# A change to a kernel

A Trainium2 kernel in Tile for eight cores. Each change is traced through the code before it is run; then its result is given, and at the end why.

## The inputs

From the reference program:

~~~python
D_MODEL = 1024
BATCH = 1
SEQ = 512
DEPTH = 1
MIX_WIDTH = D_MODEL
ATT_WIDTH = MIX_WIDTH // 2
ATT_HEAD_DIM = 64
ATT_HEADS = ATT_WIDTH // ATT_HEAD_DIM
ROT_DIM = ATT_HEAD_DIM // 4
ROPE_THETA = 500000.0
MOBA_BLOCK = 256
MOBA_TOPK = 3
Q_CHUNK = 128
MLSTM_WIDTH = MIX_WIDTH - ATT_WIDTH
MLSTM_HEADS = 4
MLSTM_HEAD_DIM = MLSTM_WIDTH // MLSTM_HEADS
MLSTM_CHUNK = 64
CONV_WIDTH = 4
NORM_EPS = 1e-6
IN_SPLITS = (ATT_WIDTH,) * 4 + (MLSTM_WIDTH,) * 5 + (MLSTM_HEADS,) * 2
kernel_name = 'hybrid_moba_mlstm_block'
_drawn_inputs = setup_float32
def setup_float32(seed: int = 0) -> dict:
    key = jax.random.key(0)
    ks = jax.random.split(key, 12)
    f32 = jnp.float32
    nrm = lambda k, shape: jax.random.normal(k, shape, f32)
    in_cols = sum(IN_SPLITS)
    return {
        'x': nrm(ks[0], (BATCH, SEQ, D_MODEL)),
        'pre_norm_g': 1.0 + 0.05 * nrm(ks[1], (DEPTH, D_MODEL)),
        'w_in': nrm(ks[2], (DEPTH, D_MODEL, in_cols)) * D_MODEL ** -0.5,
        'mlstm_i_bias': 0.1 * nrm(ks[3], (DEPTH, MLSTM_HEADS)),
        'mlstm_f_bias': jnp.linspace(3.0, 6.0, MLSTM_HEADS, dtype=f32)[None, :] + 0.01 * nrm(ks[4], (DEPTH, MLSTM_HEADS)),
        'conv_w': nrm(ks[5], (DEPTH, CONV_WIDTH, 2 * MLSTM_WIDTH)) * CONV_WIDTH ** -0.5,
        'conv_b': 0.01 * nrm(ks[6], (DEPTH, 2 * MLSTM_WIDTH)),
        'attn_out_g': 1.0 + 0.05 * nrm(ks[7], (DEPTH, ATT_WIDTH)),
        'mlstm_out_g': 1.0 + 0.05 * nrm(ks[8], (DEPTH, MLSTM_WIDTH)),
        'w_out': nrm(ks[9], (DEPTH, MIX_WIDTH, D_MODEL)) * MIX_WIDTH ** -0.5,
        'post_norm_g': 1.0 + 0.05 * nrm(ks[10], (DEPTH, D_MODEL)),
    }
def setup_float32(seed=0):
    import zlib
    import numpy as np
    out = dict(_drawn_inputs(seed))
    spreads = {}
    factors = {'mlstm_i_bias': 200.0, 'conv_b': 8.0, 'mlstm_out_g': 12.237, 'attn_out_g': 3.435}
    for name, (base, spread) in spreads.items():
        noise = np.random.default_rng([zlib.crc32(name.encode()), seed]).standard_normal(out[name].shape)
        drawn = base * np.exp(spread * noise) if base else spread * noise
        out[name] = jnp.asarray(drawn.astype(out[name].dtype))
    for name, factor in factors.items():
        out[name] = (out[name] * factor).astype(out[name].dtype)
    return out
def setup_inputs():
    return {k: jnp.asarray(v).astype(jnp.bfloat16) for k, v in setup_float32(0).items()}
~~~

## The kernel

This version passes the check below. Lines that stand in the diff are not repeated here, as marked.

~~~python
import numpy as np
import concourse.bass as bass
from concourse import mybir
F32 = mybir.dt.float32
BF = mybir.dt.bfloat16
A = mybir.AluOpType
AF = mybir.ActivationFunctionType
X = mybir.AxisListType.X
EPS = 1e-6
BIG = 1e30
def input_shard_spec():
    return {}
def _rope_tables():
    import ml_dtypes
    half = 8
    inv = np.power(np.float32(500000.0), -np.arange(half, dtype=np.float32) * np.float32(2.0 / 16))
    ang = np.arange(512, dtype=np.float32)[:, None] * inv[None, :]
    cos, sin = np.cos(ang).T, np.sin(ang).T
    c = np.ones((128, 512), np.float32)
    s = np.zeros((128, 512), np.float32)
    r = np.zeros((128, 128), np.float32)
    for h in range(2):
        o = 64 * h
        c[o : o + 8] = cos
        c[o + 8 : o + 16] = cos
        s[o : o + 8] = sin
        s[o + 8 : o + 16] = sin
        for i in range(8):
            r[o + 8 + i, o + i] = -1.0
            r[o + i, o + 8 + i] = 1.0
    return np.concatenate([c, s, r], axis=1).astype(ml_dtypes.bfloat16)
def kernel(tc, ins, outs):
    nc = tc.nc
    x = ins["x"][0]
# ... lines 35 to 50 stand in the diff
        wv = w_in.rearrange("(k p) c -> p k c", p=128)
# ... lines 52 to 66 stand in the diff
        with nc.allow_non_contiguous_dma(reason="gate columns"):
            nc.sync.dma_start(out=wt[:, :, 640:641], in_=wv[:, :, bass.ds(4608 + j4, 1)])
            nc.sync.dma_start(out=wt[:, :, 641:642], in_=wv[:, :, bass.ds(4612 + j4, 1)])
# ... lines 70 to 344 stand in the diff
            mlstm_arm()
        with tc.collective(replica_groups=[list(range(8))], shared_outs=[recv[:]], sems=1) as cc:
# ... lines 347 to 383 stand in the diff
            cc.remote_dma_broadcast_einops(every[:], mine[:], remote_sem=rsem, repeat="R p f -> S p R f")
            cc.wait_inc(rsem, 16, acquire=[every[:]])
        ov = out.rearrange("(r t) (h c) -> h t r c", r=8, h=2)
        for h in range(2):
            nc.sync.dma_start(out=ov[h], in_=every[64 * h : 64 * h + 64, :, :])
~~~

## The check

Each version is built for the chip and then run in the instruction-level simulator with its race detector on. The run must end, and the outputs must be finite and agree with the reference within bounds. A version can fail by a data race, a semaphore race, a deadlock, NaN or inf, wrong values, a read of memory that it has not written, or a refusal by the build. The simulator fills memory that was never written with NaN and refuses most reads of bytes that still belong to an earlier tile. Tile gives a tile its slot at its first write; tiles of one tag take their slots in the order in which the code first writes them, while other ready work may be reordered; a deadlock over slots is found when the kernel is built. The race detector takes semaphore waits and drains, with what follows from them, as order. Queue order serves between TensorE's matmuls and transposes, except in the row-tile case below; on another engine it does not order a compute instruction's write after an earlier compute instruction's read, whatever the distance. It also counts as data races, when nothing orders them, two engines on one PSUM bank and 32-partition quadrant, reads included; two matmuls from different row tiles of one tiling mode into one bank and quadrant; and two Pool instructions in which different Q7 cores both read or both write the same 16 partitions, the cores being counted from each operand's start partition. A wait on an engine's compute instruction covers its earlier compute instructions. Most reads of SBUF or PSUM bytes last written under another tensor's name are refused, padding included.

## Change 1, to the kernel above

~~~diff
--- before.py
+++ after.py
@@ -35,16 +35,18 @@
     w_in = ins["w_in"][0]
     w_out = ins["w_out"][0]
     out = outs[0][0]
-    pid = nc.partition_id()
-    j4 = pid % 4
-    base = pid * 128 + (pid // 4) * 1536
+    g = nc.gpsimd
+    V = nc.vector
+    S = nc.scalar
+    T = nc.tensor
     from contextlib import ExitStack
     with ExitStack() as es:
         P = es.enter_context(tc.sbuf_pool(name="main", bufs=1))
-        cnt = [0]
-        def sb(shape, dt=F32, name=None):
-            cnt[0] += 1
-            return P.tile(shape, dt, name=name or f"t{cnt[0]}")
+        PS = es.enter_context(tc.psum_pool(name="psum", bufs=1))
+        def sb(shape, dt, name):
+            return P.tile(shape, dt, name=name)
+        def bank(i, shape, dt=F32):
+            return PS.tile(shape, dt, name=f"b{i}")
         xt = sb([128, 4, 1024], BF, "xt")
         xv = x.rearrange("(t p) d -> p t d", p=128)
         wt = sb([128, 8, 642], BF, "wt")
@@ -52,15 +54,34 @@
         rope = sb([128, 1152], BF, "rope")
         ropeD = nc.inline_tensor(_rope_tables(), name="rope_tab")
         wo = sb([128, 8, 1024], BF, "wo")
-        pb = sb([128, 24], BF, "pb")
-        pf = sb([128, 24], F32, "pf")
+        prg = sb([8, 128], BF, "prg")
+        prm = sb([12, 128], BF, "prm")
+        pbias = sb([128, 2], BF, "pbias")
+        pfg = sb([128, 8], F32, "pfg")
+        pf = sb([128, 12], F32, "pf")
         gB = sb([128, 512], BF, "gB")
         xres = sb([128, 512], BF, "xres")
-        def ldw(g, pos):
-            nc.sync.dma_start(out=wt[:, :, pos * 128 : pos * 128 + 128], in_=wv[:, :, bass.ds(base + 512 * g, 128)])
-        nc.gpsimd.dma_start(out=pb[:, 0:8], in_=ins["pre_norm_g"][0].rearrange("(k p) -> p k", p=128))
-        for t in range(2):
-            nc.sync.dma_start(out=xt[:, t, :], in_=xv[:, t, :])
+        nc.sync.dma_start(out=xt[:, 0, :], in_=xv[:, 0, :])
+        nc.sync.dma_start(out=xt[:, 1, :], in_=xv[:, 1, :])
+        nc.sync.dma_start(out=prg[:], in_=ins["pre_norm_g"][0].rearrange("(k p) -> k p", p=128))
+        warm = sb([128, 512], BF, "warm")
+        V.memset(warm[:], 0.0)
+        onet = sb([128, 1], F32, "onet")
+        epst = sb([128, 1], F32, "epst")
+        tmp1 = sb([128, 1], F32, "tmp1")
+        V.memset(onet[:], 1.0)
+        V.memset(epst[:], EPS)
+        S.activation(tmp1[:], onet[:], AF.Ln)
+        idf = sb([128, 128], F32, "idf")
+        idb = sb([128, 128], BF, "idb")
+        g.memset(idf[:], 0.0)
+        g.affine_select(out=idf[:], in_=idf[:], compare_op=A.not_equal, fill=1.0, base=0, pattern=[[-1, 128]], channel_multiplier=1)
+        V.tensor_copy(idb[:], idf[:])
+        pid = nc.partition_id()
+        j4 = pid % 4
+        base = pid * 128 + (pid // 4) * 1536
+        def ldw(gi, pos):
+            nc.sync.dma_start(out=wt[:, :, pos * 128 : pos * 128 + 128], in_=wv[:, :, bass.ds(base + 512 * gi, 128)])
         ldw(2, 4)
         for t in range(2, 4):
             nc.sync.dma_start(out=xt[:, t, :], in_=xv[:, t, :])
@@ -70,275 +91,302 @@
         ldw(1, 1)
         ldw(0, 0)
         ldw(3, 2)
+        nc.sync.dma_start(out=rope[:], in_=ropeD[:, :])
         ldw(4, 3)
+        row = lambda ap: ap.rearrange("(o p) -> o p", o=1)
+        g.dma_start(out=prm[0:1, :], in_=row(ins["attn_out_g"][0, bass.ds(j4 * 128, 128)]))
+        g.dma_start(out=prm[1:2, :], in_=row(ins["mlstm_out_g"][0, bass.ds(j4 * 128, 128)]))
+        cw = ins["conv_w"][0]
+        g.dma_start(out=prm[2:6, :], in_=cw[:, bass.ds(j4 * 128, 128)])
+        g.dma_start(out=prm[6:7, :], in_=row(ins["conv_b"][0, bass.ds(j4 * 128, 128)]))
+        g.dma_start(out=prm[7:11, :], in_=cw[:, bass.ds(j4 * 128 + 512, 128)])
+        g.dma_start(out=prm[11:12, :], in_=row(ins["conv_b"][0, bass.ds(j4 * 128 + 512, 128)]))
         with nc.allow_non_contiguous_dma(reason="small params"):
-            pcol = lambda ap: ap.rearrange("(p o) -> p o", o=1)
-            nc.gpsimd.dma_start(out=pb[:, 8:9], in_=pcol(ins["attn_out_g"][0, bass.ds(j4 * 128, 128)]))
-            nc.gpsimd.dma_start(out=pb[:, 9:10], in_=pcol(ins["mlstm_out_g"][0, bass.ds(j4 * 128, 128)]))
-            cw = ins["conv_w"][0].rearrange("j c -> c j")
-            nc.gpsimd.dma_start(out=pb[:, 10:14], in_=cw[bass.ds(j4 * 128, 128), :])
-            nc.gpsimd.dma_start(out=pb[:, 14:18], in_=cw[bass.ds(j4 * 128 + 512, 128), :])
-            nc.gpsimd.dma_start(out=pb[:, 18:19], in_=pcol(ins["conv_b"][0, bass.ds(j4 * 128, 128)]))
-            nc.gpsimd.dma_start(out=pb[:, 19:20], in_=pcol(ins["conv_b"][0, bass.ds(j4 * 128 + 512, 128)]))
-            nc.gpsimd.dma_start(out=pb[:, 20:21], in_=ins["mlstm_i_bias"][0, bass.ds(j4, 1)].partition_broadcast(128))
-            nc.gpsimd.dma_start(out=pb[:, 21:22], in_=ins["mlstm_f_bias"][0, bass.ds(j4, 1)].partition_broadcast(128))
-        nc.sync.dma_start(out=rope[:], in_=ropeD[:, :])
+            g.dma_start(out=pbias[:, 0:1], in_=ins["mlstm_i_bias"][0, bass.ds(j4, 1)].partition_broadcast(128))
+            g.dma_start(out=pbias[:, 1:2], in_=ins["mlstm_f_bias"][0, bass.ds(j4, 1)].partition_broadcast(128))
         wov = w_out.rearrange("(k p) c -> p k c", p=128)
         for q in range(4):
             nc.sync.dma_start(out=wo[:, 2 * q : 2 * q + 2, :], in_=wov[:, 2 * q : 2 * q + 2, :])
         for h in range(2):
             nc.sync.dma_start(out=gB[64 * h : 64 * h + 64, :], in_=ins["post_norm_g"][0, 512 * h : 512 * h + 512].partition_broadcast(64))
             nc.sync.dma_start(out=xres[64 * h : 64 * h + 64, :], in_=x[bass.ds(pid * 64, 64), 512 * h : 512 * h + 512])
-        idf = sb([128, 128], F32, "idf")
-        idb = sb([128, 128], BF, "idb")
-        U = sb([128, 128], F32, "U")
-        tri = sb([128, 128], F32, "tri")
-        msk = sb([128, 512], F32, "msk")
         onesf = sb([128, 128], F32, "onesf")
         L = sb([128, 128], F32, "L")
-        zero = sb([128, 1], F32, "zero")
-        epst = sb([128, 1], F32, "epst")
-        onet = sb([128, 1], F32, "onet")
-        mhalf = sb([128, 4], F32, "mhalf")
-        g = nc.gpsimd
-        g.memset(mhalf[:], -0.5)
-        g.memset(zero[:], 0.0)
-        g.memset(epst[:], EPS)
-        g.memset(onet[:], 1.0)
-        g.memset(idf[:], 0.0)
-        g.affine_select(out=idf[:], in_=idf[:], compare_op=A.not_equal, fill=1.0, base=0, pattern=[[-1, 128]], channel_multiplier=1)
-        nc.vector.tensor_copy(idb[:], idf[:])
-        g.tensor_copy(pf[:, 0:8], pb[:, 0:8])
-        g.memset(onesf[:], 1.0)
-        g.affine_select(out=U[:], in_=onesf[:], compare_op=A.is_ge, fill=0.0, base=0, pattern=[[1, 128]], channel_multiplier=-1)
-        g.memset(tri[:], BIG)
-        g.affine_select(out=tri[:], in_=tri[:], compare_op=A.is_gt, fill=0.0, base=0, pattern=[[-1, 128]], channel_multiplier=1)
-        g.memset(msk[:], 0.0)
-        g.affine_select(out=msk[:, 384:512], in_=msk[:, 384:512], compare_op=A.is_ge, fill=-BIG, base=0, pattern=[[-1, 128]], channel_multiplier=1)
-        g.tensor_copy(pf[:, 8:22], pb[:, 8:22])
         send = sb([128, 8, 66], BF, "send")
         recv = sb([128, 8, 66], BF, "recv")
-        g.memset(send[:].bitcast(F32), 0.0)
+        def dummies(bk, n):
+            wp = bank(bk, [128, 512])
+            for _ in range(n):
+                T.matmul(wp[:], warm[:, 0:128], warm[:], start=True, stop=True)
+        dummies(7, 9)
         hT = sb([128, 8, 512], BF, "hT")
-        ss = sb([128, 4], F32, "ss")
-        ms = sb([128, 4], F32, "ms")
+        ssA = sb([128, 4], F32, "ssA")
+        ssB = sb([128, 4], F32, "ssB")
+        lnv = sb([128, 4], F32, "lnv")
         rstd = sb([128, 4], F32, "rstd")
-        xs = sb([128, 4, 1024], BF, "xs")
-        junk = sb([128, 1024], BF, "junk")
-        junk2 = sb([128, 1024], BF, "junk2")
-        with tc.psum_pool(name="pst", bufs=2) as pst:
-            for hf in range(2):
-                tp = pst.tile([128, 8, 256], BF, name="tp")
-                for t in (2 * hf, 2 * hf + 1):
-                    if t % 2 == 0:
-                        nc.scalar.activation(junk[:], xt[:, t, :], AF.Square, accum_out=ss[:, t : t + 1])
-                    else:
-                        nc.vector.tensor_tensor_reduce(junk2[:], xt[:, t, :], xt[:, t, :], 1.0, 0.0, A.mult, A.add, ss[:, t : t + 1])
-                    nc.vector.tensor_scalar(ms[:, t : t + 1], ss[:, t : t + 1], 1.0 / 1024, EPS, A.mult, A.add)
-                    g.tensor_tensor(rstd[:, t : t + 1], ms[:, t : t + 1], mhalf[:, 0:1], A.pow)
-                    nc.vector.tensor_scalar(xs[:, t, :], xt[:, t, :], rstd[:, t : t + 1], None, A.mult)
-                    for k in range(8):
-                        nc.tensor.transpose(tp[:, k, (t % 2) * 128 : (t % 2) * 128 + 128], xs[:, t, k * 128 : k * 128 + 128], idb[:])
+        dgx = sb([128, 4, 128], BF, "dgx")
+        junk = sb([128, 512], BF, "junk")
+        junk2 = sb([128, 512], BF, "junk2")
+        vps = []
+        for hf in range(2):
+            tp = [bank((6, 7, 2, 3)[q] if hf else q, [128, 2, 256]) for q in range(4)]
+            for t in (2 * hf, 2 * hf + 1):
+                c = slice(t, t + 1)
+                S.activation(junk[:], xt[:, t, 0:512], AF.Square, accum_out=ssA[:, c])
+                V.tensor_tensor_reduce(junk2[:], xt[:, t, 512:1024], xt[:, t, 512:1024], 1.0 / 1024, EPS, A.mult, A.add, ssB[:, c])
+                S.activation(lnv[:, c], ssA[:, c], AF.Ln, scale=1.0 / 1024, bias=ssB[:, c])
+                S.activation(rstd[:, c], lnv[:, c], AF.Exp, scale=-0.5)
+                V.tensor_scalar(dgx[:, t, :], idb[:], rstd[:, c], None, A.mult)
+                if t == 0:
+                    pgp = bank(5, [128, 8], BF)
+                    T.transpose(pgp[:], prg[:], idb[0:8, 0:8])
+                    V.tensor_copy(pfg[:], pgp[:])
                 for k in range(8):
-                    o = hT[:, k, 256 * hf : 256 * hf + 256]
-                    if k % 2 == 0:
-                        nc.scalar.activation(o, tp[:, k, :], AF.Copy, scale=pf[:, k : k + 1])
-                    else:
-                        nc.vector.tensor_scalar(o, tp[:, k, :], pf[:, k : k + 1], None, A.mult)
+                    T.matmul(tp[k // 2][:, k % 2, (t % 2) * 128 : (t % 2) * 128 + 128], xt[:, t, k * 128 : k * 128 + 128], dgx[:, t, :], start=True, stop=True)
+            for k in range(8):
+                o = hT[:, k, 256 * hf : 256 * hf + 256]
+                if k // 2 % 2 == 0:
+                    S.activation(o, tp[k // 2][:, k % 2, :], AF.Copy, scale=pfg[:, k : k + 1])
+                else:
+                    V.tensor_scalar(o, tp[k // 2][:, k % 2, :], pfg[:, k : k + 1], None, A.mult)
+            vp = bank(4 + hf, [128, 2, 130])
+            for t2 in range(2):
+                t = 2 * hf + t2
+                for k in range(8):
+                    T.matmul(vp[:, t2, :], hT[:, k, t * 128 : t * 128 + 128], wt[:, k, 512:642], start=k == 0, stop=k == 7)
+            vps.append(vp)
+        pfp = bank(0, [128, 12], BF)
+        T.transpose(pfp[:], prm[:], idb[0:12, 0:12])
+        V.tensor_copy(pf[:], pfp[:])
         def proj_T(ps, pos):
             for k in range(8):
-                nc.tensor.matmul(ps, wt[:, k, pos * 128 : pos * 128 + 128], hT[:, k, :], start=k == 0, stop=k == 7)
+                T.matmul(ps, wt[:, k, pos * 128 : pos * 128 + 128], hT[:, k, :], start=k == 0, stop=k == 7)
         def attn_arm():
-            with tc.sbuf_pool(name="attn", bufs=1) as ap, tc.psum_pool(name="aps", bufs=1) as pp, tc.psum_pool(name="aps2", bufs=2) as pp2:
+            with tc.sbuf_pool(name="attn", bufs=1) as ap:
+                msk = ap.tile([128, 512], F32, name="msk")
+                g.memset(msk[:], 0.0)
+                g.affine_select(out=msk[:, 384:512], in_=msk[:, 384:512], compare_op=A.is_ge, fill=-BIG, base=0, pattern=[[-1, 128]], channel_multiplier=1)
+                S.activation(tmp1[:], onet[:], AF.Tanh)
+                vS = ap.tile([128, 4, 128], BF, name="vS")
+                for hf in range(2):
+                    S.activation(vS[:, 2 * hf : 2 * hf + 2, :], vps[hf][:, :, 0:128], AF.Copy)
                 qk = []
                 for w in range(2):
                     pos = 1 - w
-                    ps = pp2.tile([128, 512], F32, name="big")
+                    ps = bank(2 * w, [128, 512])
                     proj_T(ps[:], pos)
                     qb = ap.tile([128, 512], BF, name=f"qb{pos}")
-                    nc.scalar.activation(qb[:], ps[:], AF.Copy, scale=0.125 if pos == 0 else 1.0)
-                    rp = pp2.tile([128, 512], F32, name="big")
-                    nc.tensor.matmul(rp[:], rope[:, 1024:1152], qb[:], start=True, stop=True)
+                    S.activation(qb[:], ps[:], AF.Copy, scale=0.125 if pos == 0 else 1.0)
+                    rp = bank(2 * w + 1, [128, 512])
+                    T.matmul(rp[:], rope[:, 1024:1152], qb[:], start=True, stop=True)
                     t2 = ap.tile([128, 512], BF, name=f"t2{pos}")
-                    nc.vector.tensor_tensor(t2[:], rp[:], rope[:, 512:1024], A.mult)
+                    V.tensor_tensor(t2[:], rp[:], rope[:, 512:1024], A.mult)
                     t1 = ap.tile([128, 512], BF, name=f"t1{pos}")
-                    nc.vector.tensor_tensor(t1[:], qb[:], rope[:, 0:512], A.mult)
+                    V.tensor_tensor(t1[:], qb[:], rope[:, 0:512], A.mult)
                     qr = ap.tile([128, 512], BF, name=f"qr{pos}")
-                    nc.vector.tensor_tensor(qr[:], t1[:], t2[:], A.add)
+                    V.tensor_tensor(qr[:], t1[:], t2[:], A.add)
                     qk.append(qr)
                 kr, qr = qk
-                vS = ap.tile([128, 4, 128], BF, name="vS")
-                vps = pp2.tile([128, 4, 128], F32, name="big")
-                for t in range(4):
-                    for k in range(8):
-                        nc.tensor.matmul(vps[:, t, :], hT[:, k, t * 128 : t * 128 + 128], wt[:, k, 512:640], start=k == 0, stop=k == 7)
-                nc.scalar.activation(vS[:], vps[:], AF.Copy)
-                zps = pp.tile([128, 512], F32, name="zps")
+                zps = bank(5, [128, 512])
                 proj_T(zps[:], 2)
                 thz = ap.tile([128, 512], F32, name="thz")
                 gz = ap.tile([128, 512], F32, name="gz")
-                nc.scalar.activation(thz[:], zps[:], AF.Tanh, scale=0.5)
-                nc.vector.scalar_tensor_tensor(gz[:], thz[:], 1.0, zps[:], A.add, A.mult)
+                S.activation(thz[:], zps[:], AF.Tanh, scale=0.5)
+                V.scalar_tensor_tensor(gz[:], thz[:], 1.0, zps[:], A.add, A.mult)
                 nm = ap.tile([128, 4, 2], F32, name="nm")
                 l = ap.tile([128, 4, 2], F32, name="l")
                 rl = ap.tile([128, 4, 2], F32, name="rl")
                 O = ap.tile([128, 4, 128], BF, name="O")
                 ssq = ap.tile([128, 4], F32, name="ssq")
                 oj = ap.tile([128, 128], F32, name="oj")
-                tps = pp.tile([128, 512], BF, name="tps")
-                for i in (3, 2, 1, 0):
+                ops = bank(4, [128, 4, 128])
+                for n_it, i in enumerate((3, 2, 1, 0)):
                     n = 128 * (i + 1)
-                    ops = pp.tile([128, 128], F32, name="ops")
                     for h in range(2):
                         sl = slice(64 * h, 64 * h + 64)
-                        sps = pp2.tile([128, 512], F32, name="big")
-                        nc.tensor.matmul(sps[:, 0:n], qr[sl, i * 128 : i * 128 + 128], kr[sl, 0:n], start=True, stop=True)
-                        sm = ap.tile([128, 512], F32, name=f"sm{h}")
-                        nc.vector.tensor_tensor_reduce(sm[:, 0:n], sps[:, 0:n], msk[:, 512 - n : 512], -1.0, 3.0e38, A.add, A.min, nm[:, i, h : h + 1])
-                        p = ap.tile([128, 512], BF, name=f"p{h}")
-                        nc.scalar.activation(p[:, 0:n], sm[:, 0:n], AF.Exp, scale=-1.0, bias=nm[:, i, h : h + 1], accum_out=l[:, i, h : h + 1])
-                        nc.vector.reciprocal(rl[:, i, h : h + 1], l[:, i, h : h + 1])
-                        ptp = pp2.tile([128, 4, 128], BF, name="ptp")
+                        sps = bank((2 * n_it + h) % 4, [128, 512])
+                        T.matmul(sps[:, 0:n], qr[sl, i * 128 : i * 128 + 128], kr[sl, 0:n], start=True, stop=True)
+                        sm = ap.tile([128, 512], F32, name=f"sm{n_it % 2}{h}")
+                        V.tensor_tensor_reduce(sm[:, 0:n], sps[:, 0:n], msk[:, 512 - n : 512], -1.0, 3.0e38, A.add, A.min, nm[:, i, h : h + 1])
+                        p = ap.tile([128, 512], BF, name=f"p{n_it % 2}{h}")
+                        S.activation(p[:, 0:n], sm[:, 0:n], AF.Exp, scale=-1.0, bias=nm[:, i, h : h + 1], accum_out=l[:, i, h : h + 1])
+                        V.reciprocal(rl[:, i, h : h + 1], l[:, i, h : h + 1])
+                        ptp = bank(6 + h, [128, 4, 128], BF)
                         for jb in range(i + 1):
-                            nc.tensor.transpose(ptp[:, jb, :], p[:, jb * 128 : jb * 128 + 128], idb[:])
-                        pT = ap.tile([128, 4, 128], BF, name=f"pT{h}")
-                        nc.vector.tensor_copy(pT[:, 0 : i + 1, :], ptp[:, 0 : i + 1, :])
+                            T.transpose(ptp[:, jb, :], p[:, jb * 128 : jb * 128 + 128], idb[:])
+                        pT = ap.tile([128, 4, 128], BF, name=f"pT{n_it % 2}{h}")
+                        V.tensor_copy(pT[:, 0 : i + 1, :], ptp[:, 0 : i + 1, :])
                         for jb in range(i + 1):
-                            nc.tensor.matmul(ops[:, sl], pT[:, jb, :], vS[:, jb, sl], start=jb == 0, stop=jb == i)
-                        nc.vector.tensor_scalar(O[:, i, sl], ops[:, sl], rl[:, i, h : h + 1], None, A.mult)
-                    nc.scalar.activation(oj[:], O[:, i, :], AF.Square, accum_out=ssq[:, i : i + 1])
-                    nc.tensor.transpose(tps[:, i * 128 : i * 128 + 128], O[:, i, :], idb[:])
+                            T.matmul(ops[:, i, sl], pT[:, jb, :], vS[:, jb, sl], start=jb == 0, stop=jb == i)
+                        V.tensor_scalar(O[:, i, sl], ops[:, i, sl], rl[:, i, h : h + 1], None, A.mult)
+                    S.activation(oj[:], O[:, i, :], AF.Square, accum_out=ssq[:, i : i + 1])
+                tps = bank(5, [128, 512], BF)
+                for i in (3, 2, 1, 0):
+                    T.transpose(tps[:, i * 128 : i * 128 + 128], O[:, i, :], idb[:])
                 gh = ap.tile([128, 1], F32, name="gh")
-                g.tensor_scalar(gh[:], pf[:, 8:9], 0.5, None, A.mult)
-                nc.vector.scalar_tensor_tensor(
+                g.tensor_scalar(gh[:], pf[:, 0:1], 0.5, None, A.mult)
+                V.scalar_tensor_tensor(
                     send[:, :, 0:64], tps[:].rearrange("p (d t) -> p d t", d=8), gh[:, 0:1], gz[:].rearrange("p (d t) -> p d t", d=8), A.mult, A.mult
                 )
                 sv = send[:].rearrange("p (t h) f -> p t h f", h=2)
                 for h in range(2):
                     sl = slice(64 * h, 64 * h + 64)
-                    g.tensor_copy(sv[sl, :, h, 64:65], ssq[sl, :].unsqueeze(2))
-                    g.tensor_tensor(sv[sl, :, h, 65:66], ssq[sl, :].unsqueeze(2), sv[sl, :, h, 64:65], A.subtract)
+                    V.tensor_copy(sv[sl, :, h, 64:65], ssq[sl, :].unsqueeze(2))
+                    V.tensor_tensor(sv[sl, :, h, 65:66], ssq[sl, :].unsqueeze(2), sv[sl, :, h, 64:65], A.subtract)
         def mlstm_arm():
-            with tc.sbuf_pool(name="ml", bufs=1) as ap, tc.psum_pool(name="mps", bufs=1) as pp, tc.psum_pool(name="mps2", bufs=2) as pp2:
-                T = lambda shape, dt, name: ap.tile(shape, dt, name=name)
-                vS = T([128, 4, 129], BF, "vS")
+            with tc.sbuf_pool(name="ml", bufs=1) as ap:
+                N = lambda shape, dt, name: ap.tile(shape, dt, name=name)
+                U = N([128, 128], F32, "U")
+                tri = N([128, 128], F32, "tri")
+                zero = N([128, 1], F32, "zero")
+                bias2 = N([128, 2], F32, "bias2")
+                g.affine_select(out=U[:], in_=onesf[:], compare_op=A.is_ge, fill=0.0, base=0, pattern=[[1, 128]], channel_multiplier=-1)
+                g.tensor_copy(bias2[:], pbias[:])
+                vS = N([128, 4, 129], BF, "vS")
                 g.memset(vS[:, :, 128:129], 1.0)
-                gp = T([128, 2, 4], F32, "gp")
+                g.memset(zero[:], 0.0)
+                ub = {}
+                for pos in (1, 0):
+                    ub[pos] = N([128, 515], BF, f"ub{pos}")
+                    g.memset(ub[pos][:, 0:3], 0.0)
+                dg = {}
+                onesb = N([128, 512], BF, "onesb")
+                for pos in (1, 0):
+                    dg[pos] = N([128, 5, 128], BF, f"dg{pos}")
+                    o = 2 + 5 * pos
+                    g.tensor_tensor(dg[pos][:], idf[:].unsqueeze(1).to_broadcast([128, 5, 128]), pf[:, o : o + 5].unsqueeze(2).to_broadcast([128, 5, 128]), A.mult)
+                    if pos == 1:
+                        g.memset(onesb[:], 1.0)
+                g.memset(tri[:], BIG)
+                g.affine_select(out=tri[:], in_=tri[:], compare_op=A.is_gt, fill=0.0, base=0, pattern=[[-1, 128]], channel_multiplier=1)
+                gh = N([128, 1], F32, "gh")
+                g.tensor_scalar(gh[:], pf[:, 1:2], 0.25, None, A.mult)
+                gp = N([128, 2, 4], F32, "gp")
+                vraw = N([128, 4, 128], F32, "vraw")
+                vsum = N([128, 4], F32, "vsum")
                 for b in range(2):
-                    vps = pp2.tile([128, 2, 130], F32, name="big")
-                    for t2 in range(2):
-                        t = 2 * b + t2
-                        for k in range(8):
-                            nc.tensor.matmul(vps[:, t2, :], hT[:, k, t * 128 : t * 128 + 128], wt[:, k, 512:642], start=k == 0, stop=k == 7)
-                    for w in range(2):
-                        nc.vector.tensor_scalar(gp[:, w, 2 * b : 2 * b + 2].unsqueeze(2), vps[:, :, 128 + w : 129 + w], pf[:, 20 + w : 21 + w], None, A.add)
-                    nc.scalar.activation(vS[:, 2 * b : 2 * b + 2, 0:128], vps[:, :, 0:128], AF.Copy)
+                    V.tensor_tensor(
+                        gp[:, :, 2 * b : 2 * b + 2], vps[b][:, :, 128:130].rearrange("p t w -> p w t"), bias2[:].unsqueeze(2).to_broadcast([128, 2, 2]), A.add
+                    )
                 fv = gp[:, 1, :]
-                af, u, l1, lf, cum, pre = (T([128, 4], F32, n) for n in ("af", "u", "l1", "lf", "cum", "pre"))
-                nc.vector.scalar_tensor_tensor(af[:], fv, -1.0, fv, A.mult, A.min)
-                nc.scalar.activation(u[:], af[:], AF.Exp)
-                nc.scalar.activation(l1[:], u[:], AF.Ln, bias=onet[:, 0:1])
-                nc.vector.scalar_tensor_tensor(lf[:], fv, 0.0, l1[:], A.min, A.subtract)
-                nc.vector.tensor_tensor_scan(cum[:], onesf[:, 0:4], lf[:], 0.0, A.mult, A.add)
-                nc.vector.tensor_tensor(pre[:], cum[:], lf[:], A.subtract)
-                sm = pp.tile([128, 16], F32, name="small")
-                nc.tensor.matmul(sm[:, 0:4], U[:], lf[:], start=True, stop=False)
-                nc.tensor.matmul(sm[:, 0:4], onesf[:], pre[:], start=False, stop=True)
-                acol, Bc = T([128, 4], F32, "acol"), T([128, 4], F32, "Bc")
-                nc.vector.tensor_tensor(acol[:], gp[:, 0, :], sm[:, 0:4], A.subtract)
-                nc.vector.tensor_copy(Bc[:], sm[:, 0:4])
-                aB = pp2.tile([128, 512], F32, name="big")
+                af, u, l1, lf = (N([128, 4], F32, n) for n in ("af", "u", "l1", "lf"))
+                V.scalar_tensor_tensor(af[:], fv, -1.0, fv, A.mult, A.min)
+                S.activation(u[:], af[:], AF.Exp)
+                S.activation(l1[:], u[:], AF.Ln, bias=onet[:, 0:1])
+                V.scalar_tensor_tensor(lf[:], fv, 0.0, l1[:], A.min, A.subtract)
+                S.activation(tmp1[:], onet[:], AF.Tanh)
                 for t in range(4):
-                    nc.tensor.matmul(aB[:, t * 128 : t * 128 + 128], acol[:, t : t + 1].to_broadcast([128, 128]), idf[:], start=True, stop=True)
-                Mr = T([128, 512], F32, "Mr")
-                nc.vector.tensor_tensor_scan(Mr[:], aB[:], zero[:, 0:1].to_broadcast([128, 512]), 0.0, A.max, A.max)
-                sm2 = pp.tile([128, 16], F32, name="small")
+                    S.activation(vraw[:, t, :], vps[t // 2][:, t % 2, 0:128], AF.Copy, accum_out=vsum[:, t : t + 1])
+                nvm = N([128, 4], F32, "nvm")
+                g.tensor_scalar(nvm[:], vsum[:], -1.0 / 128, None, A.mult)
+                g.tensor_tensor(vS[:, :, 0:128], vraw[:], nvm[:].unsqueeze(2).to_broadcast([128, 4, 128]), A.add)
+                sm = bank(6, [128, 16])
+                T.matmul(sm[:, 0:4], U[:], lf[:], start=True, stop=False)
+                for d in (1, 2, 3):
+                    T.matmul(sm[:, d:4], onesf[:], lf[:, 0 : 4 - d], start=False, stop=d == 3)
+                acol, Bc = N([128, 4], F32, "acol"), N([128, 4], F32, "Bc")
+                V.tensor_tensor(acol[:], gp[:, 0, :], sm[:, 0:4], A.subtract)
+                V.tensor_copy(Bc[:], sm[:, 0:4])
+                aB = bank(7, [128, 512])
                 for t in range(4):
-                    nc.tensor.matmul(sm2[:, t : t + 1], Mr[0:1, t * 128 : t * 128 + 128], onesf[0:1, 0:1], start=True, stop=True)
-                mt, em = T([128, 4], F32, "mt"), T([128, 4], F32, "em")
-                nc.vector.tensor_tensor(mt[:], Bc[:], sm2[:, 0:4], A.add)
-                nc.scalar.activation(em[:], mt[:], AF.Exp, scale=-1.0)
-                MD = T([128, 4, 128], F32, "MD")
-                g.tensor_tensor(MD[:], Mr[:].rearrange("p (t s) -> p t s", t=4), tri[:].unsqueeze(1).to_broadcast([128, 4, 128]), A.add)
-                E = [T([128, 512 - 128 * j], F32, f"E{j}") for j in range(4)]
+                    T.matmul(aB[:, t * 128 : t * 128 + 128], acol[:, t : t + 1].to_broadcast([128, 128]), idf[:], start=True, stop=True)
+                Mr = N([128, 512], F32, "Mr")
+                V.tensor_tensor_scan(Mr[:], aB[:], zero[:, 0:1].to_broadcast([128, 512]), 0.0, A.max, A.max)
+                sm2 = bank(6, [128, 16])
+                for t in range(4):
+                    T.matmul(sm2[:, t : t + 1], Mr[0:1, t * 128 : t * 128 + 128], onesf[0:1, 0:1], start=True, stop=True)
+                mt, em = N([128, 4], F32, "mt"), N([128, 4], F32, "em")
+                MD = N([128, 4, 128], F32, "MD")
+                E = N([128, 4, 640], F32, "E")
                 for j in range(4):
-                    nc.scalar.activation(E[j][:, 0:128], MD[:, j, :], AF.Exp, scale=-1.0, bias=acol[:, j : j + 1])
+                    V.scalar_tensor_tensor(MD[:, j, :], Mr[:, j * 128 : j * 128 + 128], acol[:, j : j + 1], tri[:], A.subtract, A.add)
                     if j < 3:
-                        nc.scalar.activation(E[j][:, 128:], Mr[:, (j + 1) * 128 :], AF.Exp, scale=-1.0, bias=acol[:, j : j + 1])
+                        S.activation(E[:, j, 128 : 512 - 128 * j], Mr[:, (j + 1) * 128 :], AF.Exp, scale=-1.0, bias=acol[:, j : j + 1])
+                S.activation(E[:, :, 0:128], MD[:], AF.Exp, scale=-1.0)
+                V.tensor_tensor(mt[:], Bc[:], sm2[:, 0:4], A.add)
+                S.activation(em[:], mt[:], AF.Exp, scale=-1.0)
                 res = []
-                for pos in (1, 0):
-                    ps = pp2.tile([128, 512], F32, name="big")
+                for w in range(2):
+                    pos = 1 - w
+                    ps = bank(2 * w, [128, 512])
                     proj_T(ps[:], pos)
-                    ub = T([128, 515], BF, f"ub{pos}")
-                    g.memset(ub[:, 0:3], 0.0)
-                    nc.scalar.activation(ub[:, 3:515], ps[:], AF.Copy)
-                    dg = T([128, 4, 128], BF, f"dg{pos}")
+                    S.activation(ub[pos][:, 3:515], ps[:], AF.Copy)
+                    cps = bank(2 * w + 1, [128, 512])
+                    T.matmul(cps[:], dg[pos][:, 4, :], onesb[:], start=True, stop=False)
                     for jj in range(4):
-                        g.tensor_scalar(dg[:, jj, :], idf[:], pf[:, 10 + 4 * pos + jj : 11 + 4 * pos + jj], None, A.mult)
-                    cb = pf[:, 18 + pos : 19 + pos]
-                    hb = T([128, 1], F32, f"hb{pos}")
-                    g.tensor_scalar(hb[:], cb, 0.5, None, A.mult)
-                    cps = pp2.tile([128, 512], F32, name="big")
-                    for jj in range(4):
-                        nc.tensor.matmul(cps[:], dg[:, jj, :], ub[:, jj : jj + 512], start=jj == 0, stop=jj == 3)
-                    th = T([128, 512], F32, f"th{pos}")
-                    cc = T([128, 512], F32, f"cc{pos}")
-                    nc.scalar.activation(th[:], cps[:], AF.Tanh, scale=0.5, bias=hb[:, 0:1])
-                    nc.scalar.activation(cc[:], cps[:], AF.Identity, bias=cb)
-                    r = T([128, 512], BF, f"r{pos}")
-                    nc.vector.scalar_tensor_tensor(r[:], th[:], 1.0, cc[:], A.add, A.mult)
+                        T.matmul(cps[:], dg[pos][:, jj, :], ub[pos][:, jj : jj + 512], start=False, stop=jj == 3)
+                    th = N([128, 512], F32, f"th{pos}")
+                    S.activation(th[:], cps[:], AF.Tanh, scale=0.5)
+                    r = N([128, 512], BF, f"r{pos}")
+                    V.scalar_tensor_tensor(r[:], th[:], 1.0, cps[:], A.add, A.mult)
                     res.append(r)
                 kS, qS = res
                 wS = []
+                sbk = {0: bank(1, [128, 512]), 1: bank(3, [128, 512]), 2: bank(7, [128, 512])}
                 for j in range(4):
                     n = 512 - 128 * j
-                    sps = pp2.tile([128, 512], F32, name="big")
-                    nc.tensor.matmul(sps[:, 0:n], kS[:, j * 128 : j * 128 + 128], qS[:, j * 128 : 512], start=True, stop=True)
-                    w = T([128, n], BF, f"w{j}")
-                    nc.vector.scalar_tensor_tensor(w[:], sps[:, 0:n], 0.25 * 128 ** -0.5, E[j][:], A.mult, A.mult)
+                    sps = sbk[1][:, 384:512] if j == 3 else sbk[j][:, 0:n]
+                    T.matmul(sps, kS[:, j * 128 : j * 128 + 128], qS[:, j * 128 : 512], start=True, stop=True)
+                    w = N([128, n], BF, f"w{j}")
+                    V.scalar_tensor_tensor(w[:], sps, 0.25 * 128 ** -0.5, E[:, j, 0:n], A.mult, A.mult)
                     wS.append(w)
-                nps = [pp.tile([128, 2, 129], F32, name=f"nps{b}") for b in range(2)]
+                nps = [bank(4 + b, [128, 2, 129]) for b in range(2)]
                 for t in range(4):
                     for j in range(t + 1):
-                        nc.tensor.matmul(nps[t // 2][:, t % 2, :], wS[j][:, (t - j) * 128 : (t - j) * 128 + 128], vS[:, j, :], start=j == 0, stop=j == t)
+                        T.matmul(nps[t // 2][:, t % 2, :], wS[j][:, (t - j) * 128 : (t - j) * 128 + 128], vS[:, j, :], start=j == 0, stop=j == t)
                 gt = []
                 for pos in (2, 3):
-                    ps = pp2.tile([128, 512], F32, name="big")
+                    ps = bank(2 * pos - 4, [128, 512])
                     proj_T(ps[:], pos)
-                    th = T([128, 512], F32, f"th{pos}")
-                    nc.scalar.activation(th[:], ps[:], AF.Tanh, scale=0.5)
+                    th = N([128, 512], F32, f"th{pos}")
+                    S.activation(th[:], ps[:], AF.Tanh, scale=0.5)
                     if pos == 2:
                         gt.append(th)
                     else:
-                        gz = T([128, 512], F32, "gz")
-                        nc.vector.scalar_tensor_tensor(gz[:], th[:], 1.0, ps[:], A.add, A.mult)
-                G = T([128, 512], F32, "G")
-                nc.vector.scalar_tensor_tensor(G[:], gt[0][:], 1.0, gz[:], A.add, A.mult)
-                den, r, vr, rs, c = (T([128, 4], F32, n) for n in ("den", "r", "vr", "rs", "c"))
-                st = T([128, 4, 6], F32, "st")
-                mv = T([128, 4, 2], F32, "mv")
+                        gz = N([128, 512], F32, "gz")
+                        V.scalar_tensor_tensor(gz[:], th[:], 1.0, ps[:], A.add, A.mult)
+                S.activation(tmp1[:], onet[:], AF.Ln)
+                G = N([128, 512], F32, "G")
+                V.scalar_tensor_tensor(G[:], gt[0][:], 1.0, gz[:], A.add, A.mult)
+                den, r, r2, vr, lv, rs, c = (N([128, 4], F32, n) for n in ("den", "r", "r2", "vr", "lv", "rs", "c"))
+                nj = N([128, 128], F32, "nj")
+                st = N([128, 2, 6], F32, "st")
+                mv = N([128, 4, 2], F32, "mv")
                 for b in range(2):
-                    nc.scalar.activation(den[:, 2 * b : 2 * b + 2].unsqueeze(2), nps[b][:, :, 128:129], AF.Abs)
-                nc.vector.tensor_tensor(den[:], den[:], em[:], A.max)
+                    S.activation(den[:, 2 * b : 2 * b + 2].unsqueeze(2), nps[b][:, :, 128:129], AF.Abs)
+                    S.activation(nj[:], nps[b][:, 0, 0:128], AF.Square, scale=128.0 ** -0.5, accum_out=mv[:, 2 * b, 1:2])
+                    V.bn_stats(st[:, b, :], nps[b][:, 1, 0:128])
+                    V.bn_aggr(mv[:, 2 * b + 1, :], st[:, b, :])
+                V.tensor_tensor(den[:], den[:], em[:], A.max)
+                V.reciprocal(r[:], den[:])
+                V.tensor_tensor(r2[:], r[:], r[:], A.mult)
+                V.tensor_tensor(vr[:], mv[:, :, 1], r2[:], A.mult)
+                S.activation(lv[:], vr[:], AF.Ln, bias=epst[:, 0:1])
+                S.activation(rs[:], lv[:], AF.Exp, scale=-0.5)
+                V.tensor_tensor(c[:], rs[:], r[:], A.mult)
+                hm = N([128, 4, 128], BF, "hm")
+                tps = bank(6, [128, 512], BF)
                 for t in range(4):
-                    nc.vector.bn_stats(st[:, t, :], nps[t // 2][:, t % 2, 0:128])
-                    nc.vector.bn_aggr(mv[:, t, :], st[:, t, :])
-                nc.vector.reciprocal(r[:], den[:])
-                nc.vector.tensor_tensor(vr[:], mv[:, :, 1], r[:], A.mult)
-                nc.vector.tensor_tensor(vr[:], vr[:], r[:], A.mult)
-                nc.vector.tensor_scalar(vr[:], vr[:], EPS, None, A.add)
-                g.tensor_tensor(rs[:], vr[:], mhalf[:], A.pow)
-                nc.vector.tensor_tensor(c[:], rs[:], r[:], A.mult)
-                hm = T([128, 4, 128], BF, "hm")
-                tps = pp.tile([128, 512], BF, name="tps")
-                for t in range(4):
-                    nc.vector.tensor_scalar(hm[:, t, :], nps[t // 2][:, t % 2, 0:128], mv[:, t, 0:1], c[:, t : t + 1], A.subtract, A.mult)
-                    nc.tensor.transpose(tps[:, t * 128 : t * 128 + 128], hm[:, t, :], idb[:])
-                gh = T([128, 1], F32, "gh")
-                g.tensor_scalar(gh[:], pf[:, 9:10], 0.25, None, A.mult)
-                nc.vector.scalar_tensor_tensor(
-                    send[:, :, 0:64], tps[:].rearrange("p (d t) -> p d t", d=8), gh[:, 0:1], G[:].rearrange("p (d t) -> p d t", d=8), A.mult, A.mult
-                )
+                    src = nps[t // 2][:, t % 2, 0:128]
+                    if t % 2 == 0:
+                        S.activation(hm[:, t, :], src, AF.Copy, scale=c[:, t : t + 1])
+                    else:
+                        V.tensor_scalar(hm[:, t, :], src, c[:, t : t + 1], None, A.mult)
+                    T.transpose(tps[:, t * 128 : t * 128 + 128], hm[:, t, :], idb[:])
+                for b in range(2):
+                    V.scalar_tensor_tensor(
+                        send[:, 4 * b : 4 * b + 4, 0:64],
+                        tps[:, 256 * b : 256 * b + 256].rearrange("p (d t) -> p d t", d=4),
+                        gh[:, 0:1],
+                        G[:, 256 * b : 256 * b + 256].rearrange("p (d t) -> p d t", d=4),
+                        A.mult,
+                        A.mult,
+                    )
+        g.memset(onesf[:], 1.0)
+        g.memset(send[:].bitcast(F32), 0.0)
+        g.memset(L[:], 0.0)
+        for d in (-64, 0, 64):
+            g.affine_select(out=L[:], in_=L[:], compare_op=A.not_equal, fill=1.0, base=d, pattern=[[-1, 128]], channel_multiplier=1)
         with tc.If(pid < 4) as cmp:
             attn_arm()
         with cmp.Else():
@@ -347,37 +395,35 @@
             (rsem,) = cc.sems
             cc.remote_dma_broadcast_einops(recv[:], send[:], remote_sem=rsem, rearrange="R p S f -> S p R f")
             cc.wait_inc(rsem, 16, acquire=[recv[:]])
-        g.memset(L[:], 0.0)
-        for d in (-64, 0, 64):
-            g.affine_select(out=L[:], in_=L[:], compare_op=A.not_equal, fill=1.0, base=d, pattern=[[-1, 128]], channel_multiplier=1)
-        with tc.psum_pool(name="fps", bufs=1) as pp:
-            ya = pp.tile([128, 512], F32, name="ya")
-            ym = pp.tile([128, 512], F32, name="ym")
-            for ps, k0 in ((ym, 4), (ya, 0)):
-                for k in range(k0, k0 + 4):
-                    for h in range(2):
-                        nc.tensor.matmul(ps[64 * h : 64 * h + 64, :], recv[:, k, 0:64], wo[:, k, 512 * h : 512 * h + 512], start=k == k0, stop=k == k0 + 3)
-            sr = sb([128, 1], F32, "sr")
-            nc.vector.reduce_sum(sr[:], recv[:, 0:4, 64:66], axis=mybir.AxisListType.XY)
-            sm = pp.tile([128, 2], F32, name="sm")
-            nc.tensor.matmul(sm[:, 0:1], L[:], sr[:], start=True, stop=True)
-            ra, ra2 = sb([128, 1], F32, "ra"), sb([128, 1], F32, "ra2")
-            nc.vector.tensor_scalar(ra[:], sm[:, 0:1], 1.0 / 512, EPS, A.mult, A.add)
-            g.tensor_tensor(ra2[:], ra[:], mhalf[:, 0:1], A.pow)
-            yms, y, yg = sb([128, 512], F32, "yms"), sb([128, 512], F32, "y"), sb([128, 512], F32, "yg")
-            nc.scalar.activation(yms[:], ym[:], AF.Copy)
-            nc.vector.scalar_tensor_tensor(y[:], ya[:], ra2[:, 0:1], yms[:], A.mult, A.add)
-            sy = sb([128, 1], F32, "sy")
-            yj = sb([128, 512], F32, "yj")
-            nc.scalar.activation(yj[:], y[:], AF.Square, accum_out=sy[:])
-            nc.vector.tensor_tensor(yg[:], y[:], gB[:], A.mult)
-            sm2 = pp.tile([128, 2], F32, name="sm2")
-            nc.tensor.matmul(sm2[:, 0:1], L[:], sy[:], start=True, stop=True)
-            rb, rb2 = sb([128, 1], F32, "rb"), sb([128, 1], F32, "rb2")
-            nc.vector.tensor_scalar(rb[:], sm2[:, 0:1], 1.0 / 1024, EPS, A.mult, A.add)
-            g.tensor_tensor(rb2[:], rb[:], mhalf[:, 0:1], A.pow)
-            mine = sb([128, 512], BF, "mine")
-            nc.vector.scalar_tensor_tensor(mine[:], yg[:], rb2[:, 0:1], xres[:], A.mult, A.add)
+        S.activation(tmp1[:], onet[:], AF.Ln)
+        dummies(7, 8)
+        ya = bank(0, [128, 512])
+        ym = bank(1, [128, 512])
+        for ps, k0 in ((ym, 4), (ya, 0)):
+            for k in range(k0, k0 + 4):
+                for h in range(2):
+                    T.matmul(ps[64 * h : 64 * h + 64, :], recv[:, k, 0:64], wo[:, k, 512 * h : 512 * h + 512], start=k == k0, stop=k == k0 + 3)
+        sr = sb([128, 1], F32, "sr")
+        V.reduce_sum(sr[:], recv[:, 0:4, 64:66], axis=mybir.AxisListType.XY)
+        sm = bank(2, [128, 2])
+        T.matmul(sm[:, 0:1], L[:], sr[:], start=True, stop=True)
+        ra, ra2 = sb([128, 1], F32, "ra"), sb([128, 1], F32, "ra2")
+        S.activation(ra[:], sm[:, 0:1], AF.Ln, scale=1.0 / 512, bias=epst[:, 0:1])
+        S.activation(ra2[:], ra[:], AF.Exp, scale=-0.5)
+        yms, y, yg = sb([128, 512], F32, "yms"), sb([128, 512], F32, "y"), sb([128, 512], F32, "yg")
+        S.activation(yms[:], ym[:], AF.Copy)
+        V.scalar_tensor_tensor(y[:], ya[:], ra2[:, 0:1], yms[:], A.mult, A.add)
+        sy = sb([128, 1], F32, "sy")
+        yj = sb([128, 512], F32, "yj")
+        S.activation(yj[:], y[:], AF.Square, accum_out=sy[:])
+        V.tensor_tensor(yg[:], y[:], gB[:], A.mult)
+        sm2 = bank(3, [128, 2])
+        T.matmul(sm2[:, 0:1], L[:], sy[:], start=True, stop=True)
+        rb, rb2 = sb([128, 1], F32, "rb"), sb([128, 1], F32, "rb2")
+        S.activation(rb[:], sm2[:, 0:1], AF.Ln, scale=1.0 / 1024, bias=epst[:, 0:1])
+        S.activation(rb2[:], rb[:], AF.Exp, scale=-0.5)
+        mine = sb([128, 512], BF, "mine")
+        V.scalar_tensor_tensor(mine[:], yg[:], rb2[:, 0:1], xres[:], A.mult, A.add)
         every = sb([128, 8, 512], BF, "every")
         with tc.collective(replica_groups=[list(range(8))], shared_outs=[every[:]], sems=1) as cc:
             (rsem,) = cc.sems
~~~

### Trace

1. The diff, in order.
 - Pools: one PSUM pool `PS`, `bufs=1`, tags b0 to b7. `pb` becomes `prg`, `prm` and `pbias`; `pf` shrinks to 12 columns.
 - Prologue: `warm` and `tmp1` are new, `onet`, `epst`, `idf`, `idb` move up, and `pid` moves after them. Parameters load as rows.
 - Norm: Ln and Exp replace `pow`; `dgx` matmuls replace scale plus transpose. `vps` is computed before the branch in banks 4 and 5.
 - Attention arm: named banks, V moved out, `ssq` packing moved from Pool to V.
 - mLSTM arm: conv bias through a matmul, centred `vS`, one `E` tile of [128,4,640], new variance.
 - Tail: `L` built before the branch, dummies, Ln and Exp for the two norms.

2. Do the banks fit? Tags b0 to b7 with one slot each make eight banks. The largest tiles are [128,512] F32, [128,2,256] F32 and [128,4,128] F32, each 2048 bytes. `vp` [128,2,130] takes 1040 bytes. Everything fits with none spare.

3. Are the parameter rows placed right? Row 0 is `attn_out_g`, row 1 `mlstm_out_g`, rows 2-5 conv taps at `j4 * 128`, row 6 its bias, rows 7-10 taps at +512, row 11 its bias. All 12 rows are written before `T.transpose(pfp[:], prm[:], idb[0:12, 0:12])`. `o = 2 + 5 * pos` gives 2..6 for pos 0 and 7..11 for pos 1, and `gh` reads columns 0 and 1. Both bf16 transposes have even counts (8 and 12) with unit step, so each pair fills an aligned word as the Trainium skill's PSUM page requires.

4. Norm, t=0: `ssA` is the square sum of columns 0:512. `tensor_tensor_reduce(..., 1.0 / 1024, EPS, ...)` gives `ssB` = EPS + sum/1024; the argument order agrees with the old attention call, `-1.0, 3.0e38`, as scale and seed. `Ln(ssA/1024 + ssB)`, then `Exp(-0.5 *)`, is the inverse root. The matmul of `xt` with diag(rstd) gives [d, token]. Storing `dgx` in BF rounds rstd by at most one part in 256 per token; the old `xs` was rounded to BF too. Each matmul there is a closed group, so the bank-wide clear by `start=True` loses nothing.

5. Banks over the norm. hf=0 uses 0..3, `pgp` 5, `vp` 4; hf=1 uses 6,7,2,3 and `vp` 5; `pfp` takes 0. Bank 7's `wp` has only matmul accessors and is free after the ninth. Bank 5's `pgp` is read into `pfg` before hf=1 writes there. For hf=1, banks 2 and 3 wait for the hf=0 evacuations, which wait for nothing later. No cycle here.

6. Does `vps` survive into both arms? The attention arm reads both in `S.activation(vS[:, 2 * hf : 2 * hf + 2, :], vps[hf][:, :, 0:128], AF.Copy)` and then takes banks 5 (`zps`) and 4 (`ops`). The mLSTM arm, later in program text but on an exclusive path, also reads `vps` before `nps` takes 4 and 5. On either executed path the reads precede the overwrite. The open matter is bookkeeping: if the release of `vps` counts Else readers when `zps` wants its slot inside the If, the build would deadlock. The printed lines do not show how releases are split over branches. This remains the chief risk.

7. Attention loop. n_it=0, i=3: n=512, h=0 bank 0, h=1 bank 1. n_it=1 takes banks 2, 3; n_it=3, i=0, takes 2, 3 again with n=128. The 64-row halves start at partitions 0 and 64, different row tiles, and always land in different banks; a bank is taken again only after the `tensor_tensor_reduce` that read it. `ops[:, i, sl]` holds eight closed groups in bank 4, issued one after another, so no open partial sum is cleared. V's reads between them share a tensor and bank, which Tile serializes. `tps` takes bank 5 after `gz` has read `zps`.

8. The packing on V: for h=1 `sv[sl]` and `ssq[sl]` both start at partition 64, one quadrant, so the different-quadrant hazard of the VectorE page does not arise. Remaining Pool operands start at partition 0 and none touches PSUM.

9. Gates: `vps[b][:, :, 128:130]` viewed as p w t matches `bias2` broadcast to [128,2,2]; only one input is in PSUM. Prefix sums: U on columns 0:4, then d=1 adds lf[0:3] to 1:4, d=2 adds lf[0:2] to 2:4, d=3 adds lf[0:1] to 3:4. Column 3 receives lf0, lf1, lf2, which is right. The first matmul set every column's bit, so the later ones add.

10. `E`: j=0 fills 128:512 from 384 columns of `Mr`, j=1 128:384 from 256, j=2 128:256 from 128, j=3 none; 0:128 comes from `MD`. The read `E[:, j, 0:n]` with n=512,384,256,128 touches only written bytes; 512:640 is never read. `MD` = Mr - acol + tri, then Exp with scale -1, equals the old biased form.

11. Conv: `dg[pos][:, 4, :]` times `onesb` adds the bias and opens the group; four taps follow with `start=False`. `ub` columns 0:3 are zeroed and 3:515 written before the reads. j=3 scores use columns 384:512 of bank 3 beside j=1's 0:384, disjoint and each closed.

12. Variance: is centring of `vS` enough? `vsum` is the head sum, `nvm` its negated mean, so every weighted sum has mean near zero, and the mean square equals the variance up to bf16 rounding. Even t write `mv[:, 2b, 1]` by `accum_out`, odd t both columns by `bn_aggr`; `mv[:, :, 1]` reads only those. Column 128 of `vS` stays 1 for the normalizer.

13. Tail: `onesf`, `send` and `L` are filled by Pool before the branch and their readers follow. `recv` keeps its collective with `acquire`. Banks 0, 1, 2, 3 and 7 are reused after arm tiles whose reads are complete. `tmp1` is written only and never read. SBUF use does not grow.

14. Weighing: arithmetic, indices, written bytes and bank orders close on the printed lines. The riskiest access is `zps` taking bank 5 after `vps[1]`; on the executed path the `vS` copies close it. Should it fail, slot bookkeeping across the branches, a deadlock at build, would come first. The forecast is a pass with that reservation.

Verdict before the run: it passes the check (chance of passing: 66 in 100).

### Result

The version deadlocked.

~~~text
concourse.bass_interp.DeadlockException: Deadlock detected!
Tile b5_363 (needed by I-364, InstMatmult from kernel.py::163) is waiting for a slot of tag 'b5' (without tag= or offset=, a tile's tag is its name) of pool 'psum' (bufs=1); all of that tag's slots are held by b5_280.
Tile b4_382 (needed by I-397, InstMatmult from kernel.py::220) is waiting for a slot of tag 'b4' (without tag= or offset=, a tile's tag is its name) of pool 'psum' (bufs=1); all of that tag's slots are held by b4_225.
Tile pT00_467 (needed by I-468, InstTensorCopy from kernel.py::218) is waiting for a slot of tag 'pT00' (without tag= or offset=, a tile's tag is its name) of pool 'attn' (bufs=1); all of that tag's slots are held by pT00_395.
Tile pT01_482 (needed by I-483, InstTensorCopy from kernel.py::218) is waiting for a slot of tag 'pT01' (without tag= or offset=, a tile's tag is its name) of pool 'attn' (bufs=1); all of that tag's slots are held by pT01_414.
Tile b6_495 (needed by I-496, InstMatmult from kernel.py::216) is waiting for a slot of tag 'b6' (without tag= or offset=, a tile's tag is its name) of pool 'psum' (bufs=1); all of that tag's slots are held by b6_464.
Tile b7_508 (needed by I-509, InstMatmult from kernel.py::216) is waiting for a slot of tag 'b7' (without tag= or offset=, a tile's tag is its name) of pool 'psum' (bufs=1); all of that tag's slots are held by b7_479.
If the tiles on a line above must be live at the same time, raise bufs= for their tag or give some of them another tag.
Core 0, ins I-365, InstMatmult from kernel.py::163 deadlocked waiting for instruction I-364, InstMatmult from kernel.py::163 to start in instruction I-365
Core 0, ins I-366, InstMatmult from kernel.py::163 deadlocked waiting for instruction I-365, InstMatmult from kernel.py::163 to start in instruction I-366
Core 0, ins I-374, InstActivation from kernel.py::194 deadlocked waiting for instruction I-371, InstMatmult from kernel.py::163 to complete in instruction I-374
[cut]
~~~

## Trying a fix

Step 6 found it: b5_280 and b4_225 are the two `vps` tiles, with readers in both arms, so `zps` (b5_363) and `ops` (b4_382) cannot get their slots. The pT, b6 and b7 lines follow. Both banks must be emptied into SBUF before the branch.

~~~diff
--- before.py
+++ after.py
@@ -155,5 +155,7 @@
                 for k in range(8):
                     T.matmul(vp[:, t2, :], hT[:, k, t * 128 : t * 128 + 128], wt[:, k, 512:642], start=k == 0, stop=k == 7)
-            vps.append(vp)
+            vf = sb([128, 2, 130], F32, f"vf{hf}")
+            S.activation(vf[:], vp[:], AF.Copy)
+            vps.append(vf)
         pfp = bank(0, [128, 12], BF)
         T.transpose(pfp[:], prm[:], idb[0:12, 0:12])
~~~

Each `vp` now has one reader, the copy before the branch, so banks 4 and 5 are free in either arm. The arms read `vf0` and `vf1`, F32 copies with every byte written, in slots never reused. They add 2080 bytes per partition. A remaining risk is a fault further on, for example in the Else arm or the tail, which the build never reached; the bank order there closes on the printed lines, so a pass is likely. Chance of passing: 84 in 100.

The patched version passed the check.

The pass confirms that the two `vps` slots were the fault; it was not run on a chip. The patch cures the deadlock for the check and keeps the projection before the branch. It gives up direct PSUM reads in the arms, at two more ScalarE copies and 2080 bytes per partition. "Both banks must be emptied into SBUF before the branch" is too strong: filling and reading separate `vp` tiles inside each arm would also free them.

## Why change 1 failed

A tile's slot is released only after all its traced accessors, and an If with its Else is scheduled as one unit; both rules come from Tile's own design. The readers of `vps` inside the arms therefore hold its slots, taken before the If, until the whole If and Else is ordered, and the If arm cannot be ordered without them. Before the change each arm took its own `vps` from a pool opened inside it, so all its writes and reads lay in that arm.

On a chip. The build stops while the instructions are being ordered, so no program exists and nothing reaches a chip.

The trace in hindsight. Step 6 reached the exact spot. It argued from the executed path, where only one arm runs, then asked whether the release counts the Else readers, and left the question open. Step 14 answered it with "on the executed path the `vS` copies close it", which is runtime reasoning applied to slots that are assigned while instructions are ordered, and kept the deadlock only as a reservation. Its statement that the bank orders close on the printed lines is false for banks 4 and 5.

The printed code showed where to look. `vps[b][:, :, 128:130]` and `vps[t // 2][:, t % 2, 0:128]` stand in `mlstm_arm`, traced after `attn_arm`. A release that waits for every accessor of one tile cannot precede them, while `bank(5, ...)` and `bank(4, ...)` inside the If need that slot with `bufs=1`. The patched version leaves those readers in place but points them at SBUF tiles whose slots no later tile needs.

Step 13's remark that the tail's banks follow completed reads presumes that the arms before it finish, and in the failing version the If arm cannot be ordered to its end. Steps 2 and 5, on the size of the banks and their order before the branch, hold.

To carry over. When a tile is written ahead of an If and read in either arm, list those readers: they hold its slot through the whole If and Else, so a tile first written inside either arm needs another free slot of that tag, or another tag. With `bufs=1` there is no other slot.
